# A change to a kernel

A Trainium2 kernel in Tile. Each change is traced through the code before it is run; then its result is given, and at the end why.

## The inputs

From the reference program:

~~~python
D_MODEL = 2048
BATCH = 1
SEQ = 256
DEPTH = 2
CHUNK = 64
Q_BLOCK = 128
N_MIXERS = 2
CONV_WIDTH = 31
N_HEADS = 16
QK_NOPE_DIM = 128
QK_ROPE_DIM = 64
V_HEAD_DIM = 128
Q_LORA_RANK = 512
KV_LORA_RANK = 512
D_FF = 4 * D_MODEL
ROPE_THETA = 10000.0
NORM_EPS = 1e-6
LN_EPS = 1e-5
N_CONV_LAYERS = (DEPTH + 1) // 2
N_MLA_LAYERS = DEPTH // 2
kernel_name = "hybrid_conformer_conv_mla_sqrelu_trunk"
_drawn_inputs = setup_inputs
def setup_inputs(seed: int = 0) -> dict:
    key = jax.random.key(seed)
    ks = iter(jax.random.split(key, 32))
    f32 = jnp.float32
    def dense(shape, fan_in):
        return jax.random.normal(next(ks), shape, f32) * (fan_in ** -0.5)
    def gain(shape):
        return 1.0 + 0.02 * jax.random.normal(next(ks), shape, f32)
    def bias(shape):
        return 0.02 * jax.random.normal(next(ks), shape, f32)
    Nc, Nm, D = N_CONV_LAYERS, N_MLA_LAYERS, D_MODEL
    x = jax.random.normal(next(ks), (BATCH, SEQ, D), f32)
    positions = jnp.broadcast_to(jnp.arange(SEQ, dtype=jnp.int32)[None, :], (BATCH, SEQ))
    return {
        "x": x,
        "positions": positions,
        "norm_mixer_g": gain((DEPTH, D)),
        "norm_mlp_g": gain((DEPTH, D)),
        "conv_w_pw1": dense((Nc, D, 2 * D), D),
        "conv_b_pw1": bias((Nc, 2 * D)),
        "conv_w_dw": dense((Nc, CONV_WIDTH, D), CONV_WIDTH),
        "conv_b_dw": bias((Nc, D)),
        "conv_ln_g": gain((Nc, D)),
        "conv_ln_b": bias((Nc, D)),
        "conv_w_pw2": dense((Nc, D, D), D),
        "conv_b_pw2": bias((Nc, D)),
        "mla_w_in": dense((Nm, D, Q_LORA_RANK + KV_LORA_RANK + QK_ROPE_DIM), D),
        "mla_q_norm_g": gain((Nm, Q_LORA_RANK)),
        "mla_kv_norm_g": gain((Nm, KV_LORA_RANK)),
        "mla_w_q_up": dense((Nm, Q_LORA_RANK, N_HEADS * (QK_NOPE_DIM + QK_ROPE_DIM)), Q_LORA_RANK),
        "mla_w_kv_up": dense((Nm, KV_LORA_RANK, N_HEADS * (QK_NOPE_DIM + V_HEAD_DIM)), KV_LORA_RANK),
        "mla_w_o": dense((Nm, N_HEADS * V_HEAD_DIM, D), N_HEADS * V_HEAD_DIM),
        "mlp_w1": dense((DEPTH, D, D_FF), D),
        "mlp_w2": dense((DEPTH, D_FF, D), D_FF),
        "final_norm_g": gain((D,)),
    }
def setup_inputs(seed=0):
    import zlib
    import numpy as np
    out = dict(_drawn_inputs(seed))
    spreads = {}
    factors = {'norm_mixer_g': 4.019,
     'conv_b_pw1': 4.105,
     'conv_ln_g': 3.94,
     'conv_ln_b': 4.626,
     'conv_b_pw2': 2.671,
     'mla_q_norm_g': 8.0,
     'mla_kv_norm_g': 8.0,
     'final_norm_g': 2.905}
    for name, (base, spread) in spreads.items():
        noise = np.random.default_rng([zlib.crc32(name.encode()), seed]).standard_normal(out[name].shape)
        drawn = base * np.exp(spread * noise) if base else spread * noise
        out[name] = __import__('jax').numpy.asarray(drawn.astype(out[name].dtype))
    for name, factor in factors.items():
        out[name] = (out[name] * factor).astype(out[name].dtype)
    return out
~~~

## The kernel

This version passes the check below. Parts that the changes do not touch are left out, as marked.

~~~python
import math
from contextlib import ExitStack
from fractions import Fraction
import concourse.bass as bass
import concourse.tile as tile
from concourse import mybir
from concourse._compat import with_exitstack
from concourse.masks import make_identity
F32 = mybir.dt.float32
F32R = mybir.dt.float32r
BF16 = mybir.dt.bfloat16
I32 = mybir.dt.int32
AF = mybir.ActivationFunctionType
ALU = mybir.AluOpType
AX = mybir.AxisListType
P = 128
D = 2048
KC = D // P
T = 2
S = T * P
FF = 4 * D
NB = 512
NNB = D // NB
W = 31
PAD = W - 1
H = 16
DN = 128
DR = 64
DV = 128
QR = 512
KR = 512
CHUNK = 64
PARTS = 4
PAD_CONST = 24
PAD_VECS = 16
PAD_SMALL = 8
PAD_RIGHT = 40
PAD_XT = 16
PAD_ASIDE = 16
PAD_KV = 48
PAD_STATS = 48
PAD_O = 16
WB = 6
LOOK = WB // 2 - 1
LAST_PE = 18
BUT_ONE_PE = 8
SIDE = 2
LAST_SIDE = (3, 6, 6)
JOIN = 14
LEAD = 7
# ... lines 51 to 59 stand in the diff
TOKENS_AT = 3
EPS = 1e-6
LN_EPS = 1e-5
SCALE = (DN + DR) ** -0.5
NEG = -1.0e30
TWO_PI = 2.0 * math.pi
def two_pi_parts(n, bits=6):
    rest = Fraction("6.283185307179586476925286766559005768394338798750")
    parts, lsb = [], Fraction(1, 8)
    for _ in range(n):
        q = (rest // lsb) * lsb
        parts.append(float(q))
        rest -= q
        lsb /= 1 << bits
    return parts
PI_PARTS = two_pi_parts(9)
@with_exitstack
def trunk_kernel(
    ctx: ExitStack,
    tc: tile.TileContext,
    x: bass.AP,
    positions: bass.AP,
    norm_mixer_g: bass.AP,
    norm_mlp_g: bass.AP,
    conv_w_pw1: bass.AP,
    conv_b_pw1: bass.AP,
    conv_w_dw: bass.AP,
    conv_b_dw: bass.AP,
    conv_ln_g: bass.AP,
    conv_ln_b: bass.AP,
    conv_w_pw2: bass.AP,
    conv_b_pw2: bass.AP,
    mla_w_in: bass.AP,
    mla_q_norm_g: bass.AP,
    mla_kv_norm_g: bass.AP,
    mla_w_q_up: bass.AP,
    mla_w_kv_up: bass.AP,
    mla_w_o: bass.AP,
    mlp_w1: bass.AP,
    mlp_w2: bass.AP,
    final_norm_g: bass.AP,
    inv_freq: bass.AP,
    out: bass.AP,
):
    nc = tc.nc
    PSUM = bass.MemoryType.PSUM
    const = ctx.enter_context(tc.tile_pool(name="const", bufs=1))
    main = ctx.enter_context(tc.tile_pool(name="main", bufs=1))
    wpool = ctx.enter_context(tc.tile_pool(name="wpool", bufs=2))
    small = ctx.enter_context(tc.tile_pool(name="small", bufs=1))
    psum, psum_cx = {}, [ExitStack()]
    def repool(name, **banks):
        psum_cx[0].close()
        psum_cx[0] = ExitStack()
        psum.clear()
        for kind, n in banks.items():
            psum[kind] = psum_cx[0].enter_context(tc.tile_pool(name=kind + name, bufs=n, space=PSUM, reuse_waits="tile"))
    ctx.callback(lambda: psum_cx[0].close())
    const.tile([P, PAD_CONST], F32, name="pad_const")
    small.tile([P, PAD_SMALL], F32, tag="pad_small", name="pad_small", bufs=1)
    edge = ctx.enter_context(tc.tile_pool(name="edge", bufs=1, side="right"))
    pad_right = edge.tile([P, PAD_RIGHT], F32, name="pad_right")
    nc.gpsimd.memset(pad_right, 0.0)
    uid = [0]
    def nm(s):
        uid[0] += 1
        return f"{s}_{uid[0]}"
    def acc_tile():
        return psum["acc"].tile([P, NB], F32, tag="acc", name=nm("acc"))
    def tr_tile():
        return psum["tr"].tile([P, NB], F32, tag="tr", name=nm("tr")) if "tr" in psum else acc_tile()
    def load(srcs, nj, pool=None):
        shape = [P, nj, sum(src.shape[-1] for src in srcs)]
        if pool is None:
            raw = wpool.tile(shape, F32, tag="raw", name=nm("raw"), bufs=3)
        else:
            raw = pool.tile(shape, F32, tag="more", name=nm("raw"), bufs=1)
        at = 0
        for src in srcs:
            nc.sync.dma_start(raw[:, :, at : at + src.shape[-1]], src)
# ... lines 140 to 229 left out
        at = 0
# ... lines 231 to 238 left out
        at = 0
# ... lines 240 to 261 left out
    xh = lambda k: xt[k // 4][:, k % 4, :S]
# ... lines 263 to 265 left out
    xh_kt = lambda k, t: xh(k)[:, t * P : (t + 1) * P]
    xl_kt = lambda k, t: xl(k)[:, t * P : (t + 1) * P]
    def residual_stage(last, gain, r_scale=None):
        ssq = small.tile([P, T, NNB], F32, tag="ssq", name=nm("ssq"), bufs=2) if last else None
# ... lines 270 to 278 left out
        def prepare(n, only=None):
            sl = slice(n * NB, (n + 1) * NB)
            if last:
                if gain is not None:
                    for j in range(2):
                        to_T(xs, 4 * n + 2 * j, xh, xl, gain)
# ... lines 285 to 306 left out
                if u == 0 and n_end:
                    before()
            if n_end:
                for t in range(T):
                    for u in range(nk // 4 - n_end, nk // 4):
                        products(u, t)
                    add(n, ps, t)
                    prepare(n, t)
                    finish(t)
            else:
                for t in range(T):
                    add(n, ps, t)
                due.append(n)
        while due:
            prepare(due.pop(0))
    NPAIR = FF // P // PARTS // 2
    A11, A22, A12, S3, S1, S2, S4 = range(7)
    class Unit:
        def __init__(self, src, nj, chunks):
            self.src, self.nj, self.chunks = src, nj, chunks
    class Chunk:
        def __init__(self, prep, run, after=(), now=None, ahead=None):
            self.prep, self.run, self.after, self.now, self.ahead = prep, run, after, now, ahead
    def hi_lo(n):
        hi = wpool.tile([P, n, NB], F32R, tag="hi", name=nm("hi"), bufs=WB)
        lo = wpool.tile([P, n, NB], F32R, tag="lo", name=nm("lo"), bufs=WB)
        return [hi, lo]
    def split_into(parts, src):
        nc.scalar.activation(parts[0], src, AF.Copy)
        nc.vector.tensor_tensor(parts[1], src, parts[0].bitcast(F32), op=ALU.subtract)
    def stream(chunks, todo, blocked, pool):
        units = list(dict.fromkeys(unit for unit, _ in chunks))
        raws, parts, homes = {}, {}, {}
        def start(home):
            if len(raws) < len(units):
                unit = units[len(raws)]
                homes[unit] = home
                raws[unit] = load([unit.src], unit.nj, home)
        done = [0]
        def next_step():
            if todo and (todo[0] not in blocked or blocked[todo[0]]()):
                todo.pop(0)()
        def prep():
            n = done[0]
            if n == len(chunks):
                return
            done[0] += 1
            unit, c = chunks[n]
            unit.chunks[c].prep(raws[unit], parts.setdefault(unit, {}))
            if done[0] < len(chunks):
                unit, c = chunks[done[0]]
                if unit.chunks[c].ahead is not None:
                    unit.chunks[c].ahead(raws[unit])
                unit, c = chunks[n]
            if c == unit.last_read:
                start(homes[unit])
        for home in (None, None, None, pool):
            start(home)
        for n, (unit, c) in enumerate(chunks):
            chunk = unit.chunks[c]
            while done[0] < min(n + WB, len(chunks)):
                for _ in range(2 if len(todo) > 4 else 1):
                    next_step()
                prep()
            if done[0] == len(chunks):
                for fn in todo[: 2 if n < len(chunks) - 1 else None]:
                    todo.remove(fn)
                    fn()
            chunk.run(parts[unit])
            if chunk.now is not None:
                chunk.now()
            todo += chunk.after
        while todo:
            todo.pop(0)()
    def mlp(layer, ssq, next_gain, finish=None, before=None, last_w1=None):
        w1, w2 = mlp_w1[layer], mlp_w2[layer]
        r2 = small.tile([P, T], F32, tag="r2", name=nm("r2"), bufs=2)
        made_stage, pre, first_tiles, blocked, n_s, sums_left = [], [], {}, {}, [0], []
        def u_tile():
            return first_tiles.pop("u", None) or mp.tile([P, 2, S], F32, tag="U", name=nm("U"), bufs=N_U)
# ... lines 387 to 393 stand in the diff
                ps = []
                def chunk(h):
                    def prep(raw, parts):
                        parts[h] = [a.rearrange("p a (j n) -> p (a j) n", n=P) for a in hi_lo(2)]
                        split_into(parts[h], raw[:, 8 * h : 8 * h + 8, :])
                    def run(parts):
                        if not ps:
# ... lines 401 to 407 stand in the diff
                                if low:
                                    nc.tensor.matmul(o, wl[:, j, :], xh(k), start=False, stop=False)
                                else:
                                    nc.tensor.matmul(o, wh[:, j, :], xh_k(k), start=k == 0, stop=False)
                                    nc.tensor.matmul(o, wh[:, j, :], xl(k), start=False, stop=k == KC - 1)
                    def out():
                        if b == 0:
                            held["u"] = u_tile()
                        nc.scalar.activation(held["u"][:, b, :], ps[0], AF.Relu)
                    if h == 0:
                        return Chunk(prep, run)
                    return Chunk(prep, run, [square, forms, part] + extra if b == 1 else [], now=out)
                unit = Unit(rows(w1, 0, KC, ((q * NPAIR + p) * 2 + b) * P, P), KC, [chunk(h) for h in range(2)])
                unit.last_read = 1
                return unit
            def square():
                n_s[0] += 1
                v = held["u"]
                if p in sevens:
                    held["f"] = f = f_tile()
                    nc.scalar.activation(f[:, 0:4, :].rearrange("p (b t) n -> p b (t n)", b=2), v, AF.Square)
                    held["src"], shape = f[:, 1:8, :], [P, 7, P]
                else:
                    nc.scalar.activation(v, v, AF.Square)
                    held["src"], shape = v, [P, 2, S]
                held["hl"] = [mp.tile(shape, F32R, tag="s" + c, name=nm("s" + c), bufs=N_S) for c in "hl"]
            def forms():
                if p in sevens:
                    f = held["f"]
                    nc.vector.tensor_tensor(
                        f[:, 4:6, :], f[:, 0:1, :].broadcast_to([P, 2, P]), f[:, 1:3, :], op=ALU.subtract
                    )
                    nc.vector.tensor_tensor(f[:, 6, :], f[:, 1, :], f[:, 5, :], op=ALU.subtract)
                    nc.vector.tensor_tensor(f[:, 7, :], f[:, 3, :], f[:, 6, :], op=ALU.subtract)
            def part():
                hs[p] = held["hl"]
                split_into(hs[p], held["src"])
            blocked[square] = lambda: n_s[0] < N_S and not (p in sevens and sums_left)
            return [up_unit(b) for b in range(2)]
        def down_units(hs, q, n2, held, final):
            sevens = SEVENS[layer][q]
            last_seven = max(sevens)
            last_plain = max((p for p in range(NPAIR) if p not in sevens), default=None)
            last = q == PARTS - 1
            if last and not made_stage:
                made_stage.append(residual_stage(True, next_gain, r2))
            nssq, _, prepare = made_stage[0] if last else (None, None, None)
            na, nb = 2 * n2, 2 * n2 + 1
            ends = (1, nb), (1, na), (0, nb), (0, na)
            banks, seen = held
            outs = {(1, nb): "P2", (1, na): "Q3", (0, nb): "P4", (0, na): "Q0"}
            tail = last and n2 == NNB // 2 - 1 and finish is not None
            kept, kept_uv = [], []
            def xs_add(n, src, t):
                sl = slice(n * NB, (n + 1) * NB)
                nc.vector.scalar_tensor_tensor(
                    out=xs[:, t, sl], in0=src, scalar=r2[:, t : t + 1], in1=xs[:, t, sl], op0=ALU.mult, op1=ALU.add
                )
            def mm(name, sh, sl, mh, ml, stop):
                if name not in banks:
                    banks[name] = acc_tile()
                mm3(banks[name], sh, sl, mh, ml, name not in seen, stop)
                seen.add(name)
            def plain(p, k, part, n, t):
                gh, gl = (a[:, k, t * P : (t + 1) * P] for a in hs[p])
                bs = n - na
                mm(outs[t, n], gh, gl, part[0][:, bs, :], part[1][:, bs, :], (last or (t, n) == (0, na)) and p == last_plain and k == 1)
            def early():
                u, v = (kept_uv[0][:, i, :] for i in range(2))
                def first():
                    nc.vector.tensor_tensor(u, u, banks["Q6"], op=ALU.subtract)
                    nc.vector.tensor_tensor(v, u, banks["Q7"], op=ALU.subtract)
                def second():
                    xs_add(nb, banks["P1"], 1)
                    xs_add(nb, v, 0)
                def third():
                    nc.vector.tensor_tensor(u, banks["Q5"], u, op=ALU.subtract)
                    nc.vector.tensor_tensor(v, banks["Q5"], v, op=ALU.subtract)
                def fourth():
                    sums_left.clear()
                    xs_add(na, u, 1)
                    xs_add(na, v, 0)
                return [first, second, third, fourth]
            def end():
                if not last:
                    xs_add(na, banks.pop("Q0"), 0)
                    seen.remove("Q0")
                    return
                for t, n in ((0, nb), (1, nb), (1, na), (0, na)):
                    xs_add(n, banks[outs[t, n]], t)
                pre.extend((prepare, n) for n in (na, nb))
            def finale():
                before(nssq)
                for t in range(T):
                    for n in (nb, na):
                        for p, parts in kept:
                            for k in range(2):
                                plain(p, k, parts[k], n, t)
# ... lines 506 to 511 stand in the diff
                    fn(n)
            def plain_unit(p):
                def chunk(k):
                    def prep(raw, parts):
                        parts[k] = hi_lo(2)
                        split_into(parts[k], raw[:, k, :].rearrange("p (b n) -> p b n", b=2))
                    def run(parts):
                        if tail and p >= NPAIR - 3:
                            if k == 0:
                                kept.append((p, parts))
                            if p == last_plain and k == 1:
                                finale()
                            return
                        for t, n in ends:
                            plain(p, k, parts[k], n, t)
                    after = []
# ... lines 528 to 534 stand in the diff
                x, tt = [], []
                gh_gl = lambda f: (a[:, f, :] for a in hs[p])
                closing = final and p == last_seven
                def run(names):
                    def fn(parts):
                        for name, f, key, i in names:
                            part = parts[key]
                            mm(name, *gh_gl(f), part[0][:, i, :], part[1][:, i, :],
                               closing and (not last or name in ("P1", "Q5", "Q6", "Q7")))
                    return fn
                def close_one():
                    sums_left.append(n2)
                    kept_uv.append(mp.tile([P, 2, NB], F32, tag="W", name=nm("W"), bufs=1))
                    nc.scalar.activation(kept_uv[0][:, 0, :], banks["P1"], AF.Copy)
                def close_two():
                    for t, n in ((1, nb), (1, na)):
                        xs_add(n, banks[outs[t, n]], t)
                def close_four():
                    while todo and last:
                        todo.pop(0)()
                    first, *others = early()
# ... lines 556 to 563 stand in the diff
                    nc.vector.tensor_tensor(
                        tt[0], x[0][:, 0:1, :].broadcast_to([P, 2, NB]), x[0][:, 1:3, :], op=ALU.add
                    )
                def one(raw, parts):
                    parts["one"] = hi_lo(1)
                    split_into(parts["one"], x[0][:, 1:2, :])
                    nc.vector.tensor_tensor(tt[1][:, 0, :], tt[0][:, 0, :], x[0][:, 2, :], op=ALU.add)
                def two(raw, parts):
                    parts["two"] = hi_lo(2)
                    split_into(parts["two"], x[0][:, 2:4, :])
                    nc.vector.tensor_tensor(tt[1][:, 1, :], tt[1][:, 0, :], x[0][:, 3, :], op=ALU.add)
                def t13(raw, parts):
                    parts["t13"] = hi_lo(2)
                    split_into(parts["t13"], tt[0])
                def t24(raw, parts):
                    parts["t24"] = hi_lo(2)
                    split_into(parts["t24"], tt[1])
                return [
                    Chunk(one, run([("P1", A11, "one", 0)]), now=close_one if closing else None, ahead=sums),
                    Chunk(
                        two, run([("Q3", S4, "two", 0), ("P2", A12, "two", 1)]),
                        now=close_two if closing and not last else None,
                    ),
                    Chunk(t13, run([("Q5", S1, "t13", 0), ("Q7", S3, "t13", 1)])),
                    Chunk(
                        t24, run([("Q6", S2, "t24", 0), ("P4", A22, "t24", 1)]),
                        now=(close_four if closing else leave if not last and n2 == q % 2 else None),
                    ),
                ], 1
            made = []
            for p in range(NPAIR):
                chunks, last_read = seven_unit(p) if p in sevens else plain_unit(p)
                unit = Unit(rows(w2, 2 * (q * NPAIR + p), 2, na * NB, 2 * NB), 2, chunks)
                unit.last_read = last_read
                made.append(unit)
            return made
        with ExitStack() as cx:
            mp = cx.enter_context(tc.tile_pool(name=f"mp{layer}", bufs=1, reuse_waits="tile"))
            todo, chunks = [], []
            mp.tile([P, PAD_ASIDE], F32, name="pad_aside")
            aside = mp.tile([P, S], F32R, name="aside")
            mp.tile([P, 64 - PAD_ASIDE], F32, name="pad_aside2")
            spare.append(lambda: mp.tile([P, 2, NB], F32, tag="W", name=nm("W"), bufs=1)[:, 0, :])
            def norm():
                r = rms_rstd(ssq, NNB, D, "n")
                nc.vector.tensor_tensor(r2, r, r, op=ALU.mult)
            def put(unit, cs=None):
                chunks.extend((unit, c) for c in (range(len(unit.chunks)) if cs is None else cs))
            def ups(hs, q):
                end = norm if q == 0 else last_w1 if q == PARTS - 1 else None
                return [
                    unit for p in MADE[layer][q]
                    for unit in up_units(
                        hs, q, p,
                        [end] if p == MADE[layer][q][-1] and end is not None
                        else [second_copy] if (q, p) == (0, MADE[layer][0][1]) else [],
                    )
                ]
            def second_copy():
                nc.scalar.activation(aside, xh(0).bitcast(F32), AF.Copy)
            hs, run = {}, ({}, set())
            for unit in ups(hs, 0):
                put(unit)
            for q in range(PARTS):
                now, hs = hs, {}
                more = ups(hs, q + 1) if q < PARTS - 1 else []
                for n2 in ((0, 1) if q % 2 else (1, 0)):
                    final = q == PARTS - 1 or n2 == 1 - q % 2
                    units = down_units(now, q, n2, run, final)
                    sevens = [p for p in SEVENS[layer][q]]
                    plain = [p for p in range(NPAIR) if p not in sevens]
                    if more:
                        for c in ORDERS[not final]:
                            put(more.pop(0) if c == "T" else units[(sevens if c == "S" else plain).pop(0)])
                        if not final:
                            assert not more and not sevens and not plain
                    else:
                        for unit in units:
                            put(unit)
                    if final:
                        run = ({}, set())
# ... lines 645 to 648 left out
    with ExitStack() as cx:
# ... lines 650 to 692 left out
        def conv_mm(c, k0, nk=4):
            for k in range(k0, k0 + nk):
                wh, wl = conv_w(UC * c + k // 8, k % 8)
                for b in range(2):
                    bs = slice(b * P, (b + 1) * P)
                    o = pss[c][b][:, :S]
                    nc.tensor.matmul(o, wh[:, bs], xh(k), start=k == 0, stop=False)
                    nc.tensor.matmul(o, wh[:, bs], xl(k), start=False, stop=False)
                    nc.tensor.matmul(o, wl[:, bs], xh(k), start=False, stop=k == KC - 1)
# ... lines 702 to 800 left out
        def dve_taps(c, fill):
            n, last = 0, turns.get("last")
            lead = 0 if c in (0, KC - 1) else LEAD
            while sum(len(v) for v in left.values()) > rest(c):
# ... lines 805 to 809 left out
                k = next((k for k in ready[:2] if k != last), None)
# ... lines 811 to 824 left out
                last = turns["last"] = k
# ... lines 826 to 859 left out
        with tc.manual_schedule():
# ... lines 861 to 885 left out
            def turn0(n):
                for j in range(2):
                    pt = acc_tile() if n == 2 else sum_tile() if n == 1 or j == 1 else None
                    to_T(xn, 4 * n + 2 * j, xh, xl, g_mix[0], pt)
# ... lines 890 to 1078 left out
        at = cx.enter_context(tc.tile_pool(name="at", bufs=1, reuse_waits="tile"))
# ... lines 1080 to 1131 left out
                raw = raws[n] = wpool.tile(shape, F32, tag="raw", name=nm("raw"), bufs=3)
# ... lines 1133 to 1156 left out
        at.tile([P, PAD_KV], F32, name="pad_kv")
# ... lines 1158 to 1536 left out
~~~

## The check

Each version is built for the chip and then run in the instruction-level simulator with its race detector on. The run must end, and the outputs must be finite and agree with the reference within bounds. A version can fail by a data race, a semaphore race, a deadlock, NaN or inf, wrong values, a read of memory that it has not written, or a refusal by the build. The simulator fills memory that was never written with NaN and refuses most reads of bytes that still belong to an earlier tile. Tile gives a tile its slot at its first write; tiles of one tag take their slots in the order in which the code first writes them, while other ready work may be reordered; a deadlock over slots is found when the kernel is built. The race detector takes semaphore waits and drains, with what follows from them, as order. Queue order serves between TensorE's matmuls and transposes, except in the row-tile case below; on another engine it does not order a compute instruction's write after an earlier compute instruction's read, whatever the distance. It also counts as data races, when nothing orders them, two engines on one PSUM bank and 32-partition quadrant, reads included; two matmuls from different row tiles of one tiling mode into one bank and quadrant; and two Pool instructions in which different Q7 cores both read or both write the same 16 partitions, the cores being counted from each operand's start partition. A wait on an engine's compute instruction covers its earlier compute instructions. Most reads of SBUF or PSUM bytes last written under another tensor's name are refused, padding included.

## Change 1, to the kernel above

~~~diff
--- before.py
+++ after.py
@@ -51,9 +51,9 @@
 REST = (16, 18, 22)
 LAST_REST = (20, 16, 0)
 FILL_AT = (5, 15)
-ORDERS = "TS" * 8, "TS" * 8
+ORDERS = "TSTO" + "TS" * 6, "TSTO" + "TS" * 6
 N_S, N_U = 10, 4
-SEVENS = tuple((tuple(range(8)),) * 3 + (last,) for last in ((0, 2, 4), (0, 2)))
+SEVENS = tuple(((0, 1, 3, 4, 5, 6, 7),) * 3 + (last,) for last in ((0, 2, 4), (0, 2)))
 MADE = tuple((range(8),) * 3 + (last,) for last in ((0, 2, 1, 3, 4, 5, 6, 7),) * 2)
 N_WARM = 14
 N_WARM_LN = (4, 20, 6)
@@ -387,7 +387,7 @@
         def f_tile():
             return first_tiles.pop("f", None) or mp.tile([P, 8, P], F32, tag="W", name=nm("W"), bufs=1)
         def up_units(hs, q, p, extra):
-            follows = q > 0
+            follows = [q > 0 and (q, p) != (1, MADE[layer][1][0]), q > 0]
             sevens = SEVENS[layer][q]
             held = {}
             def up_unit(b):
@@ -401,7 +401,7 @@
                             ps.append(acc_tile()[:, :S])
                         wh, wl = parts.pop(h)
                         o = ps[0]
-                        xh_k = lambda k: aside if k == 0 and follows else xh(k)
+                        xh_k = lambda k: aside if k == 0 and follows[b] else xh(k)
                         for low in (h, 1 - h):
                             for j in range(8):
                                 k = 8 * h + j
@@ -506,6 +506,8 @@
                         xs_add(n, banks[outs[t, n]], t)
                         prepare(n, t)
                     finish(nssq, t)
+            def leave():
+                n_s[0] -= 1
             def next_prepare():
                 if pre:
                     fn, n = pre.pop(0)
@@ -528,7 +530,7 @@
                     if p == NPAIR - 2 and last and n2 == NNB // 2 - 1:
                         after = [next_prepare]
                     if k == 1 and p == last_plain and not tail:
-                        return Chunk(prep, run, now=end)
+                        return Chunk(prep, run, now=lambda: (end(), leave() if not last and n2 == q % 2 else None))
                     return Chunk(prep, run, after)
                 return [chunk(k) for k in range(2)], 1
             def seven_unit(p):
@@ -556,8 +558,6 @@
                     if not last:
                         xs_add(nb, banks["P4"], 0)
                     todo[:0] = [first, *others]
-                def leave():
-                    n_s[0] -= 1
                 def sums(raw):
                     x.append(raw.rearrange("p j (b n) -> p (j b) n", b=2))
                     tt.extend(mp.tile([P, 2, NB], F32, tag=c, name=nm(c), bufs=1) for c in ("T", "V"))
~~~

### Trace

1. The hunks in order.
 - `ORDERS`: both strings become "TSTO" + "TS" * 6. This is the order in which units are put.
 - `SEVENS`: p = 2 turns plain for q = 0, 1, 2 in both layers. It touches W (f tile), U, sh/sl shapes, and a new bank name "Q0" in those parts.
 - `follows`: becomes a list indexed by b. (q, p, b) = (1, 0, 0) reads `xh(0)` rather than `aside`.
 - `xh_k`: indexes that list.
 - `leave`: moves up to `down_units` scope.
 - `plain_unit`: `now` runs `end()` and then possibly `leave()`.
 - The inner `leave` is removed from `seven_unit`.

2. Do the order strings consume every unit? Each holds T = 2 + 6 = 8, S = 1 + 6 = 7 and O = 1. `ups` gives 8 pairs × 2 = 16 units, and two passes take 16 T. `sevens` has 7 entries and `plain` is [2]. The line `assert not more and not sevens and not plain` holds after the second pass.

3. Is the plain arithmetic right outside the last part? `outs` sends (1,nb) to P2, (1,na) to Q3, (0,nb) to P4 and (0,na) to Q0. The closing code adds exactly P2, Q3 and P4 to those outputs through `close_two` and `xs_add(nb, banks["P4"], 0)`. Q0 goes through `xs_add(na, banks.pop("Q0"), 0)`. `early` reads only P1, Q5, Q6 and Q7, so nothing is counted twice.

4. Are the start and stop flags right? `last_plain` is 2. Stop is set for (0,na) at k = 1, which is Q0 alone. P2, Q3 and P4 are stopped by the closing unit p = 7, which comes after O in the final pass of each of parts 0 to 2. Start comes from `name not in seen`. S for p = 0 precedes O, so P2, Q3 and P4 are already in `seen`. Q0 starts at k = 0, and `seen.remove("Q0")` makes the next part start it afresh, including q = 3 with the banks carried from q = 2.

5. Do the PSUM banks suffice? The `repool` call is left out. In the passing code, q = 3, n2 = 0 carries seven banks from q = 2, and the plain unit p = 1 then opens Q0 before p = 4 (or p = 2 in layer 1) closes. So eight slots are already used. Now O opens Q0 while seven are held, and no T runs between O's two chunks. The slot before it belonged to T's `ps`, whose last reader is the Relu in `out`, traced earlier. The next T takes the slot after `end` has read Q0.

6. Can that make a cycle? In q = 0 the ups fill chunks 0..31, T is 32-33, S 34-37, T 38-39 and O 40-41. When chunk 41 runs, preps reach chunk 46, whose hi/lo slot waits for chunk 40. Chunk 40 waits only for Q0's slot, freed by the Relu after chunk 39. `end` waits for 41, and prep 47 waits for 41 too. Nothing ahead of `end` on VectorE needs the T after O, so this closes.

7. Is `r2` written before the earlier use in `end`? Previously its first reader stood at the close of the pass; now it is chunk 41. `norm` joins `todo` after chunk 31, behind square, forms and part. Pairs add three entries per four chunks (four for p = 1, with `second_copy`), and at least one step is taken per iteration, so there is no backlog. `square` is not blocked, with n_s = 7. The four entries go at iterations 32, 33, 34 and 35. `norm` is therefore traced six iterations before `end`, and Tile orders the pair.

8. Does the n_s count stay right? Eight squares of q plus two of q + 1 give 10, so pairs 2 and 3 of q + 1 (pairs 1 and 3 at q = 2) wait in `todo`. The second pass has n2 == q % 2: for q = 0 the order is (1, 0) and for q = 1 it is (0, 1). There, S p0 leaves, then O leaves, then six more S leave, making eight. Without the new call only seven would leave, but `leave() if not last and n2 == q % 2` supplies the eighth. The count ends at 10 - 8 + 6 = 8, the same as at the start.

9. O has two chunks where S had four, so are steps short? At the second pass `todo` holds the four `early` steps and six pair entries.
 - The first T takes two steps per iteration, which finishes `first` to `fourth`.
 - After S p0 leaves, the next T runs square, forms and part of pair 2 (pair 1 at q = 2), then stops at pair 3.
 - After O leaves, T5a runs pair 3's three entries.
 - U tiles: pairs 2 and 3 (1 and 3 at q = 2) are done before T5a's `out` opens its U, so four slots hold.
 - At the tail, pair 7's square has six leaves behind it, and the last S gives four iterations for its three entries.
 Every `hs[p]` is set before its unit runs; for p = 2 that is almost a pass ahead.

10. Are the sh/sl slots physically free in step with the count? p0's tiles have their last reader in S p0 of the second pass, and p2's have theirs in O's k = 1 chunk. Both matmul groups are traced before `leave`, so the eleventh pair's tiles are first written in `part` afterwards. The tag is sized to its largest tile, [P, 7, P] = 896 floats; the plain [P, 2, S] is 512, so no space grows.

11. W and U: pair 2 opens no f tile. `forms` does nothing for it, and `part` splits U squared in place, all of it written by the two Relus. `blocked` exempts it from `sums_left`, which protects only W. One W writer fewer cannot add a wait.

12. The raw rotation: plain returns `last_read` 1 and chunk k = 1 is its last reader of raw, so `start(homes[unit])` comes after that read. A down unit's raw is [P, 2, 1024] and an up unit's is [P, 16, 128]: both 2048 floats. `ahead=sums` fires in the prep before "one"; O is followed by T, so T/V see no closer neighbours.

13. `follows`: `xh(0)` holds the value that `second_copy` puts into `aside`, and the low pass reads `xh(k)` with k = 0 in every part, so it is alive at q = 1. The printed writer of xh within `mlp`, `prepare`, comes in the last part. Both forms are F32R moving operands. Closures: `b`, `n2`, `q` and `last` are function parameters or locals, and `seven_unit` finds `leave` in the enclosing scope. In the last part the lambda's condition is false.

14. Operands of the new Q0 add: one PSUM input, an SBUF xs slice and a [P, 1] scalar, as in every other `xs_add` that reads a bank. A VectorE instruction may take one tensor from PSUM, by the Trainium skill's page on PSUM, so it is legal. xs has no other printed reader at that point that Tile would not order.

15. Weighing: no fault found. The riskiest access is Q0 taking the eighth bank amid the interleaved ups; it is closed by the Relu before it and by `banks.pop("Q0")` read in `end` before the next T. The remaining risk lies in the unseen pool setup. The forecast is a pass.

Verdict before the run: it passes the check (chance of passing: 86 in 100).

### Result

The version passed the check. It also gave the right result on a Trainium2 chip.

## Why change 1 passed

A near version deadlocked:

~~~text
DeadlockException: Deadlock detected!
Tile U_1382_9364 (needed by I-9365, InstActivation from kernel.py::416) is waiting for a slot of tag 'U' of pool 'mp0' (bufs=4); all of that tag's slots are held by U_1246_8521, U_1276_8724, U_1311_8933, U_1346_9142.
Tile raw_1385_9370 (needed by I-9371, InstDMACopy from kernel.py::139) is waiting for a slot of tag 'raw' of pool 'wpool' (bufs=3); all of that tag's slots are held by raw_1351_9151, raw_1368_9255, raw_1374_9280.
[cut]
~~~

From that version to this one:

~~~diff
--- before.py
+++ after.py
@@ -507,4 +507,6 @@
                         prepare(n, t)
                     finish(nssq, t)
+            def leave():
+                n_s[0] -= 1
             def next_prepare():
                 if pre:
@@ -529,5 +531,5 @@
                         after = [next_prepare]
                     if k == 1 and p == last_plain and not tail:
-                        return Chunk(prep, run, now=end)
+                        return Chunk(prep, run, now=lambda: (end(), leave() if not last and n2 == q % 2 else None))
                     return Chunk(prep, run, after)
                 return [chunk(k) for k in range(2)], 1
@@ -557,6 +559,4 @@
                         xs_add(nb, banks["P4"], 0)
                     todo[:0] = [first, *others]
-                def leave():
-                    n_s[0] -= 1
                 def sums(raw):
                     x.append(raw.rearrange("p j (b n) -> p (j b) n", b=2))
~~~

Passing hangs on a counter that must balance. Turning pair 2 into a plain unit leaves only seven seven-units in each of parts 0 to 2, while the ups of each part still make eight `square` calls, each doing `n_s[0] += 1`. The new `now=lambda: (end(), leave() if not last and n2 == q % 2 else None)` on the plain unit supplies the eighth `leave()`. So in these parts the count goes from 8 to 10 in the first pass and ends at 10 - 8 + 6 = 8.

The near version kept plain `now=end`. By the code, its count starts parts at 8, then 9 (10 - 7 + 6), then 10. At q = 2 the first pass then runs no square for the pairs of q = 3: `blocked[square]` asks `n_s[0] < N_S`, with N_S = 10. Four made pairs keep their U tiles, and N_U = 4. The second pass opens with a T, whose `out` needs a fifth U before any seven-unit has left.

The message fits: `U_1382_9364` waits with four U tiles holding all of tag 'U' of `mp0`, and `raw_1385_9370` waits behind. That the stop is at q = 2 is likely: the message does not name the part, and the rest of its cycle is cut. The rule comes from the code's counts, and the slot refusal from the message.

The trace in hindsight. The forecast was right. Step 8 decided it: it counted eight leaves with the new call and seven without, though it did not follow seven to a full 'U' tag. Step 9 is false in "pair 7's square has six leaves behind it": the units that leave before pair 7's second T are pairs 0, 2, 1, 3, 4, 5 and 6, seven, so the count there is 10 - 7 + 5 = 8, below 10. Step 15 ranks "Q0 taking the eighth bank" as the riskiest access and does not weigh the counter, which is what the near version broke. Step 5 rested on the left-out `repool` call; the pass settles that the banks sufficed in the build.

To carry over. When a unit of a pipelined schedule changes kind, check that every counter its old kind decremented is still decremented as often as it is incremented, and carry any shortfall through all parts until it meets the pool's slot number.
